# A change to a kernel

A Trainium2 kernel in raw Bass. Each change is traced through the code before it is run; then its result is given, and at the end why.

## The inputs

From the reference program:

~~~python
D_MODEL = 2048
BATCH = 1
SEQ = 256
DEPTH = 1
CHUNK = 64
D_CONV = 1024
CONV_WIDTH = 31
N_HEADS = 16
HEAD_DIM = 64
D_ATTN = N_HEADS * HEAD_DIM
IDX_HEADS = 16
IDX_DIM = 64
TOPK_MAX = 256
Q_BLOCK = 128
N_BRANCH = 2
D_FF = -(-8 * D_MODEL // (3 * 256)) * 256
EPS = 1e-6
SZ_GLU = 2 * D_CONV
SZ_IQ = IDX_HEADS * IDX_DIM
SZ_GATE = N_BRANCH * D_MODEL
OFF_1 = SZ_GLU
OFF_2 = OFF_1 + D_ATTN
OFF_3 = OFF_2 + D_ATTN
OFF_4 = OFF_3 + D_ATTN
OFF_5 = OFF_4 + SZ_IQ
OFF_6 = OFF_5 + IDX_DIM
OFF_7 = OFF_6 + IDX_HEADS
D_IN = OFF_7 + SZ_GATE
MIX_WIDTH = D_MODEL
ATTN_WIDTH = MIX_WIDTH // 2
CONV_WIDTH_2 = MIX_WIDTH - ATTN_WIDTH
N_HEADS_2 = 8
HEAD_DIM_2 = ATTN_WIDTH // N_HEADS_2
QK_DIM = HEAD_DIM_2 // 2
CONV_K = 3
D_FF_2 = ((8 * D_MODEL + 3 * 256 - 1) // (3 * 256)) * 256
N_BUCKETS = 32
MAX_DISTANCE = 128
NORM_EPS = 1e-6
SUBLN_EPS = 1e-5
IN_COLS = 3 * ATTN_WIDTH + 3 * CONV_WIDTH_2
_drawn_inputs = setup_inputs
def setup_inputs(seed=0):
    out = dict(first_inputs(seed))
    for name, value in second_inputs(seed + 1).items():
        if name != "x":
            out[name + "_2"] = value
    return out
def setup_inputs(seed=0):
    import zlib
    import numpy as np
    out = dict(_drawn_inputs(seed))
    spreads = {}
    factors = {'b_conv_ln': 5.285,
     'g_post_ffn': 2.715,
     'lambda_q2_2': 8.0,
     'lambda_k2_2': 8.0,
     'lambda_q1_2': 8.0,
     'lambda_k1_2': 8.0,
     'subln_gain_2': 2.93}
    for name, (base, spread) in spreads.items():
        noise = np.random.default_rng([zlib.crc32(name.encode()), seed]).standard_normal(out[name].shape)
        drawn = base * np.exp(spread * noise) if base else spread * noise
        out[name] = __import__('jax').numpy.asarray(drawn.astype(out[name].dtype))
    for name, factor in factors.items():
        out[name] = (out[name] * factor).astype(out[name].dtype)
    return out
~~~

## The kernel

This version passes the check below. Parts that the changes do not touch are left out, as marked.

~~~python
import itertools
from collections import deque, namedtuple
import numpy as np
import concourse.bass as bass
from concourse import mybir
T = 256
D = 2048
KW = 31
FCUT = [(0, 24), (24, 20)]
NRAW = 4
ASIDE = {4: 0, 5: 1, 7: 2}
VEC1 = 112
NSPL = 4
AHEAD = 2
NAPART = 4
ACTK = 24
FIRST = [10, 11, 0, 2, 1, 3, 8, 4, 5, 6]
Unit = namedtuple("Unit", "kind src off kt n tag value")
# ... lines 19 to 25 stand in the diff
         4: Form((0, 0), ((0, 1), (0, 0)), 0, 1, ("A", 1, 1)),
         5: Form((0, 0), ((1, 0), (0, 0)), 1, 0, ("S", 0)),
         6: Form((0, 0), ((1, 1), (0, 0)), 1, 1, ("S", 1)),
         7: Form((1, 0), ((1, 1), (1, 0)), 1, 1, ("S", 2))}
# ... lines 30 to 33 left out
    at, out = 0, {}
# ... lines 35 to 54 left out
        self.before = None
        self.duo = False
class Plan:
    def __init__(self):
        self.units, self.pieces, self.chunks = [], [], []
        self.ada_at, self.mark = {}, {}
        self.later, self.owed, self.turn = [], 0.0, 0
# ... lines 62 to 68 stand in the diff
            self.ada_at.setdefault(len(self.pieces), []).append(len(self.units))
            self.units.append(Unit("ada", "w_ada", (tag[0] * 16 + tag[1]) * 128 * 2048, 4, 512, tag, self.ada_no[tag]))
    def chunk(self, kind, j, x, by, st=None, first=True, last=True, apart=False, evictions=2):
        if st is None:
            st = self.turn
            self.turn ^= 1
        ch = Chunk(kind, j, x, st, first, last, apart, by)
        ch.before = self.last_of.get(st) if first else None
        self.chunks.append(ch)
        if last:
            for _ in range(evictions):
                self.count[by] += 1
                ch.emptied.append(self.count[by])
            self.last_of[st] = ch
        return ch
    def mm(self, ch, src, off, kt, n, k0, share=0.0):
        for half in range(2):
# ... lines 86 to 88 left out
            self.pieces.append(Piece(len(self.units), half, h, n, ch, range(k0 + half * h, k0 + half * h + h), None, None))
        self.units.append(Unit("mm", src, off, kt, n, None, None))
        self.owed += share
        if self.owed >= 1:
            self.owed -= 1
            self.ada(self.later, 1)
    def three(self, chs, src, blocks):
        order = [(ch, half) for half in range(2) for ch in chs]
        for i, c in enumerate(blocks):
            for half in range(2):
# ... lines 99 to 101 left out
                self.pieces.append(Piece(len(self.units), half, 2, 512, ch, range(2 * h, 2 * h + 2), None, None))
            self.units.append(Unit("mm", src, c * 4 * 128 * 2048, 4, 512, None, None))
            yield i
    def cols(self, ch, src, c, kgs, nkg, share=0.0):
        for i, g in enumerate(kgs):
            self.mm(ch, src, (c * nkg + g) * 128 * 2048, 4, 512, 4 * i, share)
# ... lines 108 to 111 left out
    def duo(self, chs, srcs, nkg):
        def unit(side, g):
            src, c = srcs[side]
            self.in_duo.add(len(self.units))
            self.units.append(Unit("mm", src, (c * nkg + g) * 128 * 2048, 4, 512, None, None))
            return len(self.units) - 1
        star = {}
        rest = [[(g, half) for g in range(nkg) if g != STAR for half in range(2)] for _ in range(2)]
        loaded = {}
        for what in DUO:
            if what in FORMS:
                f = FORMS[what]
                ch, (side, half) = chs[f.side], f.raw
                for a in sorted({side, *(a for a, _ in f.add or ())}):
# ... lines 126 to 143 left out
def make_plan():
# ... lines 145 to 172 left out
    p.cols(p.chunk("v1", 0, "h", "ACT"), "w_in", 9, range(4), 4)
    p.here("ga")
    p.owed -= 1.5
    for j in range(4):
        p.cols(p.chunk("ga", j, "h", "ACT"), "w_in", 16 + j, range(4), 4, 0.5)
    p.here("gc")
    for j in range(4):
        p.cols(p.chunk("gc", j, "h", "ACT"), "w_in", 12 + j, range(4), 4, 0.65)
    p.here("attn")
    for j in range(4):
        p.cols(p.chunk("attn", j, "at", "DVE"), "w_attn_out", j, range(2), 2, 0.75)
    p.here("conv")
    for j in range(4):
        p.cols(p.chunk("conv", j, "ct", "DVE"), "w_conv_out", j, range(2), 2, 0.5)
    p.here("wo")
    for j in range(4):
        p.cols(p.chunk("wo", j, "mix", "DVE", apart=j == 3), "w_o", j, range(4), 4, 0.7)
# ... lines 190 to 195 left out
    for j in range(2):
        p.cols(p.chunk("k2", j, "g0", "ACT"), "w_in_2", 2 + j, range(4), 4)
    for j in range(2):
        p.cols(p.chunk("v2", j, "g0", "ACT"), "w_in_2", 4 + j, range(4), 4)
    p.here("conv2")
    for j in range(2):
        p.cols(p.chunk("gatec2", j, "g0", "ACT"), "w_in_2", 8 + j, range(4), 4)
        p.cols(p.chunk("hc2", j, "g0", "DVE"), "w_in_2", 10 + j, range(4), 4)
        p.cols(p.chunk("gateb2", j, "g0", "ACT"), "w_in_2", 6 + j, range(4), 4)
    p.here("out2")
    for c in (0, 2):
        two = []
        for d in range(2):
            two.append(p.chunk("out2a", c + d, "at2", None, last=False))
            p.cols(two[d], "w_out_2", c + d, range(2), 4)
# ... lines 211 to 217 stand in the diff
def plan_ffn(p, layer, ext):
# ... lines 219 to 228 stand in the diff
                chs = [p.chunk(kind, (layer, part, c), f"f{layer}", "DVE", st=st + i) for i, kind in enumerate(("gate", "up"))]
                p.duo(chs, [("w_gate" + ext, f0 // 4 + c), ("w_up" + ext, f0 // 4 + c)], 4)
                continue
            ch = p.chunk("gate", (layer, part, c), f"f{layer}", "ACT")
            p.cols(ch, "w_gate" + ext, f0 // 4 + c, range(4), 4)
# ... lines 234 to 242 stand in the diff
        self.value = {s: i + 1 for i, s in enumerate(steps)}
        self.n = 0
    def __call__(self, *step):
        return self.sem, self.value[step if len(step) > 1 else step[0]]
    def one(self, *step):
        self.n += 1
        assert self(*step)[1] == self.n, (step, self.n)
        return self.sem, 1
class Waits:
    def __init__(self, engine):
        self.engine, self.passed = engine, {}
    def wait_ge(self, sem, value):
        if self.passed.get(sem.name, 0) < value:
            self.passed[sem.name] = value
            self.engine.wait_ge(sem, value)
class Lane:
    def __init__(self):
        self.jobs, self.n = [], 0
    def begin(self, slot, job):
        self.n += 1
        self.jobs.append([slot, self.n, job])
    def slot(self, s):
        for job in sorted(j for j in self.jobs if j[0] <= s):
# ... lines 266 to 268 left out
            except StopIteration:
                self.jobs.remove(job)
def build(nc, A):
# ... lines 272 to 281 left out
    P = make_plan()
    M = P.mark
    NP = len(P.pieces)
# ... lines 285 to 287 left out
    raw = [sb(f"raw{i}", [4, 512]) for i in range(NRAW)]
# ... lines 289 to 292 left out
    GT = sb("GT", [D])
# ... lines 294 to 309 left out
    def at(name, off, shape, dt=f32):
        return nc.alloc_sbuf_tensor_at(name, [128] + shape, dt, offset=P0 + off)
    qT = at("qT", 0, [8, T])
    kT = at("kT", 8192, [8, T])
    CTh = at("CTh", 0, [8, T], f32r)
    CTl = at("CTl", 8192, [8, T], f32r)
# ... lines 316 to 323 left out
    ATh = at("ATh", 50176, [8, T], f32r)
    ATl = at("ATl", 58368, [8, T], f32r)
# ... lines 326 to 339 left out
    stg = [at(f"stg{i}", 75776 + 2048 * i, [512]) for i in range(6)]
    SG = at("SG", 75776, [2, 512])
    FT = at("FT", 75776 + 4096, [4, T])
# ... lines 343 to 360 stand in the diff
    GROW = at("GROW", 75776 + 2048 * 6, [128])
    assert P0 + 75776 + 2048 * 6 + 512 <= nc.sbuf_usable_end
    bank = [nc.alloc_psum_tensor(f"bank{i}", [128, 512], f32) for i in range(6)]
# ... lines 364 to 366 left out
    def cols(n):
        spare[0] += n
        assert spare[0] <= 256
        return STT[:, spare[0] - n:spare[0]]
    ss1, rr1, eps1 = cols(2), cols(2), cols(1)
    m8 = [[cols(8) for _ in range(2)] for _ in range(2)]
    att_mx, att_sm, att_rc = [[[cols(4) for _ in range(2)] for _ in range(2)] for _ in range(3)]
    rr_res = [cols(2) for _ in range(4)]
    rr_mod = cols(2)
    xx, xm_sum, mm_sum, lin = [cols(2) for _ in range(4)]
    xm, mm = cols(8), cols(8)
# ... lines 378 to 381 left out
    def r32(ap):
        return ap.bitcast(f32)
# ... lines 384 to 386 left out
        return slice(j * 512, j * 512 + 512)
    def tk(t):
        return slice(t * 128, t * 128 + 128)
# ... lines 390 to 396 stand in the diff
    x_in = [S(f"x{i}_in") for i in range(2)]
    hi_done, lo_done, pe_done, pe_t0, hi_used = [S(n) for n in ("hi_done", "lo_done", "pe_done", "pe_t0", "hi_used")]
    emptied = {"ACT": S("act_emptied"), "DVE": S("dve_emptied")}
    ada_done = S("ada_done")
    def steps(name, items):
        return Steps(nc, name, items)
# ... lines 403 to 452 left out
    res_dve = [steps("res0_dve", ["sum0", "mean0", "inv0", "xsum0", "msum0", "lin0", "quad0", (0, 0), "minv0", "xs0",
# ... lines 454 to 458 left out
    res_dve.append(steps("res3_dve", ["sum0", "mean0", "inv0", (0, 0), (1, 0), "sum1", "mean1", (2, 0), "inv1", *TQ[3:]]))
    res_act = [
# ... lines 461 to 473 left out
    part_act = [steps(f"part{n}_act", list(R(4, 16))) for n in R(3)]
# ... lines 475 to 478 left out
    add_done = S("add_done")
    s_act = {n: steps(f"s{n}_act", ["hi"]) for n in DUOS}
    s_dve = {n: steps(f"s{n}_dve", [*"abcdefghij", "lo"]) for n in DUOS}
    held = {n: steps(f"held{n}", [(p, c, HELD[k]) for p, c in d_items for k in DUO if k in HELD]) for n in DUOS}
    silu = {n: steps(f"silu{n}", [(p, c, t) for p, c in d_items for t in R(2)]) for n in DUOS}
    upm = {n: steps(f"upm{n}", [(p, c, t) for p, c in d_items for t in R(2)]) for n in DUOS}
    f_turn = [steps(f"f{n}_turn", [(p, c, i) for p, c in f_items for i in R(16)]) for n in R(2)]
    f_act = [steps(f"f{n}_act", f_items) for n in R(2)]
    f_dve = [steps(f"f{n}_dve", f_items) for n in R(2)]
# ... lines 488 to 503 left out
    ends = {ch.p1: ch for ch in P.chunks if ch.last}
    aparts = [ch for ch in P.chunks if ch.apart]
    final = {"wo": 0, "out2c": 2}
    last_of = dict(zip((ch.p1 for ch in aparts), range(4)))
    def chunk_of(kind, j):
        return next(ch for ch in P.chunks if ch.kind == kind and ch.j == j and ch.last)
    def empty(kind, j, t):
        ch = chunk_of(kind, j)
        return emptied[ch.by], ch.emptied[t]
    def summed(ch, t):
        if ch.apart and t == 0:
            return pe_t0, aparts.index(ch) + 1
        return pe_done, ch.p1 + 1
# ... lines 517 to 528 stand in the diff
                place[i] = pinned[-1]
            else:
# ... lines 531 to 539 stand in the diff
        turns[i] = len(got) + 1
        freed_by[i] = got[-1] if got else None
        got.append(i)
    def flat(i):
        b = aside[ASIDE[i]] if i in ASIDE else raw[place[i]]
        return b[:, :, :].rearrange("p a b -> p (a b)")
    def landing(i):
        return (aside_in[ASIDE[i]], 16) if i in ASIDE else (raw_in[place[i]], 16 * turns[i])
    def raw_of(unit, half):
        return flat(unit)[:, half * 1024:half * 1024 + 1024]
    adds = [p for p in range(NP) if P.pieces[p].add]
    add_no = {p: i + 1 for i, p in enumerate(adds)}
    closing = {}
    for p in range(NP):
        pc = P.pieces[p]
# ... lines 555 to 557 left out
    def piece_aps(p):
        pc = P.pieces[p]
        n = pc.kt * pc.n
        return flat(pc.unit)[:, pc.half * n:pc.half * n + n], high_of(p)[:, 0:n], low_of(p)[:, 0:n]
    b2a = next(ch for ch in reversed(P.chunks) if ch.kind == "out2a")
    homes = []
    for b, oh, ol, read in ((M["ffn00"], 0, 24576, M["wo"]), (M["in2"], 0, 24576, aparts[1].p0 + 4), (M["ffn10"], 50176, 58368, b2a.p1 + 1)):
        for i in R(2):
            homes.append((b + i, at(f"home_h{b}_{i}", oh + 4096 * i, [1024], f32r), at(f"home_l{b}_{i}", ol + 4096 * i, [1024], f32r), read))
    home = {p: (hi, lo, read) for p, hi, lo, read in homes}
    def high_of(p):
        return home[p][0] if p in home else whi[p % NSPL]
# ... lines 570 to 577 stand in the diff
        elif x == "at":
            w.wait_ge(*att_act[0]("hi", k // 2))
            w.wait_ge(*att_act[1]("hi", k // 2))
        elif x == "ct":
# ... lines 582 to 584 left out
        elif x == "f0" and k < 4:
            w.wait_ge(*q0_dve[0]("hi", k // 2 * 2, t))
        elif x in ("g0", "f1") and k < 4:
            w.wait_ge(*q0_act[1 if x == "g0" else 2](k, t))
        elif x == "f0":
            w.wait_ge(*part_act[0](k))
        elif x == "g0":
            w.wait_ge(*part_act[1](k))
        elif x == "f1":
            w.wait_ge(*part_act[2](k))
        elif x == "at2":
            w.wait_ge(*dif_act[0](f"hi{k // 4}"))
            w.wait_ge(*dif_act[1](f"hi{k // 4}"))
        elif x == "ct2":
# ... lines 599 to 601 left out
    def wait_lo(w, x, k, t):
# ... lines 603 to 607 left out
        elif x == "ct":
# ... lines 609 to 611 left out
        elif x == "f0" and k < 4:
            w.wait_ge(*q0_dve[0]("lo", t))
        elif x in ("g0", "f1") and k < 4:
            w.wait_ge(*q0_dve[1 if x == "g0" else 2]("lo", k, t))
        elif x == "f0":
# ... lines 617 to 621 left out
        elif x == "at2":
            w.wait_ge(*dif_dve[0](f"lo{k // 4}"))
            w.wait_ge(*dif_dve[1](f"lo{k // 4}"))
        elif x == "ct2":
            w.wait_ge(*c2_dve("lo", k // 2 * 2))
        else:
            w.wait_ge(*f_dve[int(x[1])](int(x[2]), k // 4))
# ... lines 629 to 632 left out
    def tj_ready(name, t):
        if name == "qi0":
            return empty("first0", 3, t)
        if name == "k4":
            return empty("k1", 0, t)
        if name in ("u0", "u4"):
            return u_dve(int(name == "u4"), t)
        return empty("part", (3, {"qi4": 1, "q0": 7, "q4": 8, "k0": 9}[name]), t)
    TJ_SLOT = [63, 64, 65, 66, 71, 72, 75, 76, 77, 78, 79, 80, 81, 82, 83, 91, 92]
    SEL0 = M["kiwi"] + 4
    ATT0 = M["kiwi"] + 20
    CONV0 = 78
    SUM0 = 163
    def conv_slot(n):
# ... lines 647 to 653 stand in the diff
        return bank[4 + 2 * t + c // 2][:, c % 2 * 128:c % 2 * 128 + 128]
    DIF0 = M["conv2"] - 12
    def part_banks(q):
        return bank[4 + 2 * (q % 2)], bank[5 + 2 * (q % 2)]
# ... lines 658 to 661 left out
    def turn_slot(n, part, c):
        last = c == FCUT[part][1] // 4 - 1
        end = chunk_of("up", (n, part, c)).p1
        return end + (2 if last or n not in DUOS else 7), 4 if last else 2
    def rows_of(n, j, t):
        if n == 0:
            return empty("wo", j, t)
        if n == 2:
            return empty("out2c", j, t)
        return times[n](j, t)
    def sync(e):
        w = Waits(e)
        def load(i):
            u = P.units[i]
            if i not in ASIDE and freed_by[i] is not None:
                o = freed_by[i]
                old = P.units[o]
                if old.kind == "mm":
                    w.wait_ge(hi_done, final_piece[o] + 1)
# ... lines 681 to 688 stand in the diff
                landing(i)[0], 16)
        for t in R(2):
            e.dma_start(X[:, t, :], A["x"][tk(t), :]).then_inc(x_in[t], 16)
        for i in R(len(P.units)):
# ... lines 693 to 697 left out
        for t in R(2):
            for q in R(4):
                w.wait_ge(*res_dve[3](q, t))
# ... lines 701 to 704 left out
    for p in R(NP):
        for unit in [P.pieces[p].unit, *(a for a, _ in P.pieces[p].add or ())]:
# ... lines 707 to 711 left out
    def in_order(s):
        ch = P.pieces[s].chunk
        return not (s in starts or s - 1 in starts or ch.kind == "kiwi" or ch.apart and s > ch.p1 - NAPART)
    uses = list(itertools.accumulate(int(in_order(s)) for s in R(NP)))
    def tensor(e):
# ... lines 717 to 722 left out
        def piece(s):
# ... lines 724 to 728 left out
            pc = P.pieces[s]
# ... lines 730 to 735 left out
            if s == ch.p0 and ch.duo:
                w.wait_ge(*part_act[2 * ch.j[0]](15))
                w.wait_ge(*(g_dve[2](15) if ch.j[0] else m_dve("lo", 14)))
            if ch.kind == "kiwi":
# ... lines 740 to 750 left out
                i.then_inc(pe_done, 1)
# ... lines 752 to 755 left out
            if ch.apart and s == ch.p1:
                half(s, 0).then_inc(pe_t0, 1)
                for p in R(s - NAPART + 1, s + 1):
                    half(p, 1).then_inc(pe_done, 1)
# ... lines 760 to 768 left out
            one_pass(s, 2, 0, 1).then_inc(pe_done, 1)
        def form(s):
# ... lines 771 to 794 left out
            i.then_inc(pe_done, 1)
# ... lines 796 to 819 left out
        def first_quarter(n, t):
# ... lines 821 to 831 left out
            w.wait_ge(*(res_dve[n](0, t) if n else res_dve[0](f"xs{t}")))
# ... lines 833 to 836 left out
        def begin(n):
            a = (B0, B1, B2)[n]
            b = a + 1
            ch = P.pieces[a].chunk
# ... lines 841 to 858 left out
            one_pass(a, 1, 1).then_inc(pe_done, 1)
            one_pass(b, 1, 1).then_inc(pe_done, 1)
# ... lines 861 to 879 left out
        def gate_row(n):
            w.wait_ge(*gr_dve(n))
            w.wait_ge(*pro_pool("ident"))
# ... lines 883 to 888 stand in the diff
            yield 1
        def bias_rows():
            w.wait_ge(rb_in, 32)
# ... lines 892 to 894 left out
        def t_job(n):
# ... lines 896 to 898 left out
            if TJ[n] == "ki":
                w.wait_ge(*empty("kiwi", 0, 0))
# ... lines 901 to 910 left out
        def select():
            w.wait_ge(*tj_act("qi4", 1))
            w.wait_ge(*tj_act("ki"))
            w.wait_ge(*empty("part", (3, 9), 1))
# ... lines 915 to 924 left out
        def attend(t):
# ... lines 926 to 929 left out
            for g in R(4):
# ... lines 931 to 951 left out
                w.wait_ge(*empty("part", (3, 6), t))
                w.wait_ge(*empty("v1", 0, t))
# ... lines 954 to 985 left out
        def quarter(n, q):
# ... lines 987 to 991 left out
            else:
                w.wait_ge(*part_act[n](7))
                w.wait_ge(*(g_dve[n](7) if n else m_dve("lo", 6)))
            for t in R(2):
                w.wait_ge(*(res_dve[n](q, t) if n else xs_act(q, t)))
# ... lines 997 to 1008 left out
        def t2_job(i):
# ... lines 1010 to 1012 left out
            else:
                w.wait_ge(*g_dve[1](11))
                w.wait_ge(*part_act[1](11))
            if name == "u":
                w.wait_ge(*empty("hc2", j, t))
                src = stg[2 + t]
            else:
                w.wait_ge(*empty("gateb2", j, t))
# ... lines 1021 to 1023 left out
        def differ(t):
# ... lines 1025 to 1027 left out
            w.wait_ge(*part_act[1](15))
            for g in R(4):
# ... lines 1030 to 1054 left out
                for j in R(2):
                    if g >= 2 * j:
                        w.wait_ge(*empty("v2", j, 1))
# ... lines 1058 to 1111 left out
    def scalar(e):
# ... lines 1113 to 1116 left out
        def split(p):
# ... lines 1118 to 1121 left out
            if p in home:
                w.wait_ge(pe_done, home[p][2])
            elif p >= NSPL:
# ... lines 1125 to 1127 left out
                else:
                    w.wait_ge(pe_done, p - NSPL + 1)
# ... lines 1130 to 1132 left out
        def evict(ch, ts=R(2)):
            for t in ts:
# ... lines 1135 to 1181 left out
                elif ch.kind == "gate" and not ch.duo:
                    n, part, c = ch.j
                    w.wait_ge(*summed(ch, t))
                    if n:
                        w.wait_ge(*res_dve[2](f"minv{t}"))
# ... lines 1187 to 1189 left out
                elif ch.kind == "down" and ch.j[1] == 0:
                    n, _, j = ch.j
                    w.wait_ge(*summed(ch, t))
                    w.wait_ge(*res_dve[2 * n](3, 1))
                    copy(FO[:, t, cs(j)], B[:, :]).then_inc(emptied["ACT"], 1)
                elif ch.kind == "down":
                    n, _, j = ch.j
                    w.wait_ge(emptied["DVE"], ch.emptied[t])
                    i = 2 * j + t
                    w.wait_ge(*f_dve[n](1, 4))
# ... lines 1200 to 1204 left out
                elif ch.kind in ("q2", "k2", "gateb2", "gatec2"):
                    w.wait_ge(*summed(ch, t))
                    w.wait_ge(*res_dve[1](f"minv{t}"))
# ... lines 1208 to 1216 left out
                elif ch.kind == "v2":
                    w.wait_ge(*summed(ch, t))
                    w.wait_ge(*res_dve[1](f"minv{t}"))
                    e.activation(VV[:, t, cs(ch.j)], B[:, :], ACT.Identity, scale=RR[:, t:t + 1]).then_inc(
                        emptied["ACT"], 1)
        def hold(p):
# ... lines 1223 to 1226 left out
            w.wait_ge(pe_done, p + 1)
            before = d_items.index((part, c)) - 1
            if before < 0:
                w.wait_ge(*res_dve[2 * n](3, 1))
                w.wait_ge(*rows_of(2 * n, 3, 1))
            elif i >= 2:
                w.wait_ge(*upm[n](*d_items[before], i - 2))
            copy(SNP[:, i, :], bank[2 * pc.chunk.st + FORMS[pc.form].t][:, :]).then_inc(*held[n].one(part, c, name))
        def gates(n, part, c):
            for t in R(2):
                w.wait_ge(*empty("gate", (n, part, c), t))
                gate_free(n, part, c)
                if n:
                    w.wait_ge(*res_dve[2](f"minv{t}"))
# ... lines 1241 to 1243 left out
        def forms_high(n):
            w.wait_ge(*s_dve[n]("j"))
            copy(SH[:, :, :], S32[:, :, :]).then_inc(*s_act[n].one("hi"))
# ... lines 1247 to 1273 left out
        def u_tanh(j, t):
            g = PART[2 + 2 * j][:, t, :]
            w.wait_ge(*empty("part", (3, 3 + 2 * j), t))
# ... lines 1277 to 1301 left out
        def attend(t):
            nk = 128 * (t + 1)
            bs = [bank[7]] if t == 0 else [bank[6], bank[5]]
            for g in R(4):
# ... lines 1306 to 1323 left out
                copy(ATh[:, 2 * g:2 * g + 2, tk(t)], tri(bs[0][:, 0:256], 2)).then_inc(*att_act[t].one("hi", g))
# ... lines 1325 to 1346 left out
        def conv_act():
# ... lines 1348 to 1356 left out
            for c in R(8):
# ... lines 1358 to 1361 left out
                copy(CTh[:, c, :], cv[:, c, :]).then_inc(*cv_act.one("hi", c))
# ... lines 1363 to 1373 left out
        def gate_row(n):
            w.wait_ge(*gr_pe(n))
            if n:
                w.wait_ge(grow_out, 16)
            copy(GROW[0:16, :], bank[4][0:16, 0:128]).then_inc(*gr_act.one(n))
            w.wait_ge(*gr_act(n))
# ... lines 1380 to 1386 stand in the diff
                w.wait_ge(*cv_dve(KW - 1, 1, 0))
            w.wait_ge(grow_out, 16 * (n + 1))
            e.dma_start(GPB[:, :], A["grow"][n].partition_broadcast(128)).then_inc(row_in, 16)
# ... lines 1390 to 1395 left out
        def root(n, ap, after, name):
            w.wait_ge(*after)
            e.activation(ap, ap, ACT.Sqrt).then_inc(*res_act[n].one(name))
        def res_square(n, q, t):
            w.wait_ge(*res_dve[n](q, t))
# ... lines 1401 to 1403 left out
            w.wait_ge(*(res_act[n](*QT[j - 2]) if j >= 2 else sq_act[n](3, 1)))
            w.wait_ge(*sq_act[n](2, 1))
            square(stg[4 + j % 2][:, :], X[:, t, cs(q)], SUMS[:, 8 * k + 4 * t + q:8 * k + 4 * t + q + 1]).then_inc(
                *res_act[n].one(q, t))
        res_sq = [0, 0, 0, 0]
        def row_squares(j, t):
            w.wait_ge(*rows_of(0, j, t))
# ... lines 1411 to 1439 left out
        def gain_hi(n, t, *blocks):
            for c in blocks:
                w.wait_ge(*q0_pe[n](t))
                w.wait_ge(pe_done, B1 if n == 1 else M["out2"])
# ... lines 1444 to 1472 left out
        def scaled(q):
            for t in R(2):
                w.wait_ge(*res_dve[0](q, t))
                w.wait_ge(*res_dve[0](f"xs{t}"))
# ... lines 1477 to 1482 left out
        def modulated(q):
            bs = part_banks(q)
            for i, c in enumerate(R(4 * q, 4 * q + 4, 2)):
                w.wait_ge(*part_pe[0](c))
                for j in R(2):
                    w.wait_ge(pe_done, B0)
                    e.activation(HTh[:, c + j, :], bs[i][:, j * T:j * T + T], ACT.Identity, bias=MB[:, 1, c + j:c + j + 1],
                                 scale=MA[:, 1, c + j:c + j + 1]).then_inc(*part_act[0].one(c + j))
# ... lines 1491 to 1499 left out
        def norm_gained(n):
            gain = "g3" if n == 1 else "g4"
            for q in R(4):
                bs = part_banks(q)
                for i, c in enumerate(R(4 * q, 4 * q + 4, 2) if q else ()):
                    w.wait_ge(*part_pe[n](c))
                    w.wait_ge(pe_done, B1 if n == 1 else M["out2"])
                    for j in R(2):
                        e.activation(HTh[:, c + j, :], bs[i][:, j * T:j * T + T], ACT.Identity,
                                     scale=vec(gain, c + j)).then_inc(*part_act[n].one(c + j))
# ... lines 1510 to 1516 left out
        def turned(n, part, c):
            w.wait_ge(*f_turn[n](part, c, 15))
            if c == 0:
                w.wait_ge(pe_done, M[f"ffn{n}{part}"])
            copy(ACTh[:, 4 * c:4 * c + 4, :], FT[:, :, :]).then_inc(*f_act[n].one(part, c))
# ... lines 1522 to 1528 left out
        def differ(t):
            nk = 128 * (t + 1)
            b = {k: bank[dif_bank(t, k)] for k in ("TR", "PV", "OT0", "OT1")}
            for g in R(4):
# ... lines 1533 to 1548 left out
                if g == 0:
                    w.wait_ge(*res_dve[1](3, 1))
# ... lines 1551 to 1560 left out
            for g in R(2):
                w.wait_ge(*dif_dve[t](f"ev{g}"))
                copy(ATh[:, 4 * g:4 * g + 4, tk(t)], tri(stg[t][:, :], 4)).then_inc(*dif_act[t].one(f"hi{g}"))
# ... lines 1564 to 1568 left out
        def conv2_act():
# ... lines 1570 to 1574 left out
            for c in R(0, 8, 2):
                w.wait_ge(*c2_dve("norm", c + 1))
                copy(pair(CTh, c), cv2[:, c:c + 2, :].rearrange("p a b -> p (a b)")).then_inc(*c2_act.one("hi", c))
# ... lines 1578 to 1583 left out
        for _ in sqrt_table():
# ... lines 1585 to 1595 left out
        for _ in first_h(0):
# ... lines 1597 to 1666 left out
    def vector(e):
        w = Waits(e)
        lane = Lane()
        M_, A_, S_ = ALU.mult, ALU.add, ALU.subtract
        def stt(dst, a, s, b, op0, op1):
            return e.scalar_tensor_tensor(dst, a, s, b, op0, op1)
        def low(p):
            src, hi, lo = piece_aps(p)
            if p in home:
                w.wait_ge(pe_done, home[p][2])
            elif p >= NSPL:
                w.wait_ge(pe_done, p - NSPL + 1)
            w.wait_ge(hi_done, p + 1)
            e.tensor_tensor(lo, src, r32(hi), S_).then_inc(lo_done, 1)
        def ada(i):
            which, c = P.units[i].tag
            layer = which // 3
# ... lines 1684 to 1704 left out
        def lambda_full():
            w.wait_ge(vec2_in, 16)
            w.wait_ge(*pro_act("exp"))
            e.tensor_tensor(LC[:, 5:6], LC[:, 3:4], LC[:, 2:3], S_).then_inc(*pro_dve.one("lam2"))
# ... lines 1709 to 1712 left out
        def first_h(g):
# ... lines 1714 to 1722 left out
            for c in HG[g]:
                w.wait_ge(*fh_act(c))
                w.wait_ge(*fh_dve("h", c))
                e.tensor_tensor(HTl[:, c, :], xT[:, c, :], r32(HTh[:, c, :]), S_).then_inc(*fh_dve.one("lo", c))
            yield 1
        def times_row(n, j, t, src):
            w.wait_ge(row_in, 16 * (n + 1))
            w.wait_ge(*sq_act[n](j, t))
            if n in (0, 2):
                dst = (FO if n == 0 else FO2)[:, t, cs(j)]
                if n == 0:
                    w.wait_ge(pe_done, M["conv"])
# ... lines 1735 to 1745 left out
        def evict(ch, ts=R(2)):
            for t in ts:
                B = bank[2 * ch.st + t][:, :]
                if ch.kind == "part" and ch.j[0]:
# ... lines 1750 to 1752 left out
                    w.wait_ge(*empty("part", (j - 1, n), t))
                    e.tensor_tensor(VV[:, t, 0:512] if (j, n) == (3, 6) else pt, B, pt, A_).then_inc(emptied["DVE"], 1)
                elif ch.kind == "attn":
                    w.wait_ge(*summed(ch, t))
                    w.wait_ge(*empty("ga", ch.j, t))
                    stt(MIX[:, t, cs(ch.j)], MIX[:, t, cs(ch.j)], 1.0, B, A_, M_).then_inc(emptied["DVE"], 1)
                elif ch.kind == "conv":
                    w.wait_ge(*summed(ch, t))
                    w.wait_ge(*empty("gc", ch.j, t))
                    stt(GC[:, t, cs(ch.j)], GC[:, t, cs(ch.j)], 1.0, B, A_, M_).then_inc(emptied["DVE"], 1)
                    w.wait_ge(emptied["DVE"], ch.emptied[t])
                    w.wait_ge(*empty("attn", ch.j, t))
# ... lines 1765 to 1774 left out
                elif ch.kind == "up":
# ... lines 1776 to 1779 left out
                    if n:
                        w.wait_ge(*res_dve[2](f"minv{t}"))
# ... lines 1782 to 1785 left out
                elif ch.kind == "down" and ch.j[1]:
                    n, _, j = ch.j
                    w.wait_ge(*summed(ch, t))
                    w.wait_ge(*empty("down", (n, 0, j), t))
                    e.tensor_tensor(FO[:, t, cs(j)], B, FO[:, t, cs(j)], A_).then_inc(emptied["DVE"], 1)
                elif ch.kind == "hc2":
                    w.wait_ge(*summed(ch, t))
                    w.wait_ge(*empty("gatec2", ch.j, t))
                    stt(stg[2 + t][:, :], B, RR[:, t:t + 1], stg[2 + t][:, :], M_, M_).then_inc(emptied["DVE"], 1)
            if ch.kind == "up" and ch.duo:
                n, part, c = ch.j
                for t in R(2):
                    sg = SG[:, t, :]
                    w.wait_ge(*silu[n](part, c, t))
                    w.wait_ge(*empty("up", ch.j, t))
# ... lines 1801 to 1804 left out
                    m.then_inc(*upm[n].one(part, c, t))
# ... lines 1806 to 1811 left out
        def u_mul(j, t):
            a, g = PART[1 + 2 * j][:, t, :], PART[2 + 2 * j][:, t, :]
            w.wait_ge(*u_act(j, t))
            w.wait_ge(*empty("part", (3, 2 + 2 * j), t))
# ... lines 1816 to 1854 left out
        def attend(t):
# ... lines 1856 to 1860 left out
            for g in R(4):
# ... lines 1862 to 1875 left out
                e.tensor_tensor(ATl[:, 2 * g:2 * g + 2, tk(t)], tri(bs[0][:, 0:256], 2),
                                r32(ATh[:, 2 * g:2 * g + 2, tk(t)]), S_).then_inc(*ad.one("lo", g))
# ... lines 1878 to 1887 left out
        def conv():
# ... lines 1889 to 1910 left out
            for hf in R(2):
                e.tensor_tensor(halves[hf], halves[hf], mean, S_).then_inc(*cv_dve.one("centre", hf))
# ... lines 1913 to 1922 left out
            for c in R(8):
                w.wait_ge(*cv_act("hi", c))
                e.tensor_tensor(CTl[:, c, :], cv[:, c, :], r32(CTh[:, c, :]), S_).then_inc(*cv_dve.one("lo", c))
                if c % 2:
                    yield 1
        def mix_t(j, t):
            hs = slice(4 * j, 4 * j + 4)
            w.wait_ge(*mt_act(j, t))
            stt(HTl[:, hs, tk(t)], tri(bank[6 + t][:, :], 4), 0.5, r32(HTh[:, hs, tk(t)]), M_, S_).then_inc(
# ... lines 1932 to 1938 left out
        def add(n, q, t):
            src = (FO, FO, FO2, FO)[n]
            w.wait_ge(*res_dve[n](f"inv{t}"))
            w.wait_ge(*rows_of(n, q, t))
            if n == 0:
                w.wait_ge(x_in[t], 32)
            else:
                w.wait_ge(*res_dve[n - 1](q, t))
            stt(X[:, t, cs(q)], src[:, t, cs(q)], rr_res[n][:, t:t + 1], X[:, t, cs(q)], M_, A_).then_inc(
                *res_dve[n].one(q, t))
        def mean(n, out, k, t, after, name):
# ... lines 1950 to 1952 left out
            w.wait_ge(*res_dve[n](f"{name}sum{t}"))
            e.tensor_scalar(out, out, 1.0 / D, EPS, M_, A_).then_inc(*res_dve[n].one(f"{name}mean{t}"))
        def inverse(n, out, t, name):
            w.wait_ge(*res_act[n](f"{name}root{t}"))
            e.reciprocal(out, out).then_inc(*res_dve[n].one(f"{name}inv{t}"))
        def cross(j, t):
            w.wait_ge(*rows_of(0, j, t))
# ... lines 1960 to 1997 left out
        def scaled(t):
            inverse(0, rr_mod[:, t:t + 1], t, "m")
            w.wait_ge(*res_dve[0](f"minv{t}"))
            w.wait_ge(*res_dve[0](0, t))
# ... lines 2002 to 2005 left out
        def high(t, *blocks):
            src = tri(stg[2 + t][:, :], 4)
            for c in blocks:
                w.wait_ge(*q0_act[0](c + 1, t))
                w.wait_ge(pe_done, B0)
                e.tensor_copy(HTh[:, c:c + 2, tk(t)], src[:, c:c + 2, :]).then_inc(*q0_dve[0].one("hi", c, t))
        def rest(n, t, *blocks):
            if n == 0:
                w.wait_ge(*q0_dve[0]("hi", 2, t))
                e.tensor_tensor(HTl[:, 0:4, tk(t)], tri(stg[2 + t][:, :], 4), r32(HTh[:, 0:4, tk(t)]), S_).then_inc(
                    *q0_dve[0].one("lo", t))
            for c in blocks:
                w.wait_ge(*q0_act[n](c // 2 * 2 + 1, t))
                stt(HTl[:, c, tk(t)], q0_block(c, t), vec("g3" if n == 1 else "g4", c),
                    r32(HTh[:, c, tk(t)]), M_, S_).then_inc(*q0_dve[n].one("lo", c, t))
# ... lines 2021 to 2058 left out
                rest(n, 1, 0, 1, 2, 3)
        def forms_left(n):
            q = 4 * STAR
            (h00, l00), (h01, l01), (h10, l10), (h11, l11) = [
# ... lines 2063 to 2069 stand in the diff
                    ("a", s1, h10, h11, A_, None), ("b", s3, h00, h10, S_, None), ("c", s1, s1, l10, A_, "a"),
                    ("d", s3, s3, l00, A_, "b"), ("e", s1, s1, l11, A_, "c"), ("f", s3, s3, l10, S_, "d"),
                    ("g", s2, s1, h00, S_, "e"), ("h", s2, s2, l00, S_, "g"), ("i", s4, h01, s2, S_, "h"),
                    ("j", s4, s4, l01, A_, "i")):
                if after:
                    w.wait_ge(*d(after))
                e.tensor_tensor(out, a, b, op).then_inc(*d.one(name))
# ... lines 2077 to 2082 stand in the diff
            (ua, ha), (ub, hb) = P.pieces[p].add
            dst = raw_of(P.pieces[p].unit, P.pieces[p].half)
            arrived(w, ua)
            arrived(w, ub)
            if add_no[p] > 1:
                w.wait_ge(add_done, add_no[p] - 1)
            e.tensor_tensor(dst, raw_of(ua, ha), raw_of(ub, hb), S_).then_inc(add_done, 1)
        def pieces_ahead(s):
            for p in ahead(s):
                if s >= 0:
                    for i in P.ada_at.get(p, ()):
                        ada(i)
                    if s == 2:
                        for _ in first_h(1):
# ... lines 2097 to 2100 left out
        def norm_modulated():
# ... lines 2102 to 2104 left out
            for q in R(1, 4):
                bs = part_banks(q)
                for i, c in enumerate(R(4 * q, 4 * q + 4, 2)):
                    sg = stg[c // 2 % 4]
                    w.wait_ge(*part_act[0](c + 1))
# ... lines 2110 to 2119 left out
                    e.tensor_tensor(pair(HTl, c), sg[:, :], r32(pair(HTh, c)), S_).then_inc(*m_dve.one("lo", c))
# ... lines 2121 to 2124 left out
        def norm_gained(n):
# ... lines 2126 to 2131 left out
            for q in R(1, 4):
                bs = part_banks(q)
                for i, c in enumerate(R(4 * q, 4 * q + 4, 2)):
                    w.wait_ge(*part_act[n](c + 1))
                    for j in R(2):
                        stt(HTl[:, c + j, :], bs[i][:, j * T:j * T + T], vec(gain, c + j), r32(HTh[:, c + j, :]), M_,
                            S_).then_inc(*g_dve[n].one(c + j))
# ... lines 2139 to 2144 left out
            for t in R(2):
                mean(n, RR[:, 2 * n - 2 + t:2 * n - 1 + t], 4 + n, t, res_act[n](3, t), "m")
            for t in R(2):
                inverse(n, RR[:, 2 * n - 2 + t:2 * n - 1 + t], t, "m")
        def turned(n, part, c, ops):
            before = f_items.index((part, c)) - 1
            for t in R(2):
                w.wait_ge(*(upm[n](part, c, t) if n in DUOS and (part, c) in d_items else empty("up", (n, part, c), t)))
            if before >= 0:
                w.wait_ge(*f_act[n](*f_items[before]))
                w.wait_ge(*f_dve[n](*f_items[before]))
# ... lines 2156 to 2161 left out
            for i in R(16):
                f, k = slice(32 * (i // 4), 32 * (i // 4) + 32), slice(32 * (i % 4), 32 * (i % 4) + 32)
                src = SG[k, :, :].rearrange("p t (b c) -> p t b c", b=4)[:, :, :, f]
                dst = FT[f, :, :].rearrange("p b (t c) -> p t b c", t=2)[:, :, :, k]
                e.transpose(dst, src).then_inc(*f_turn[n].one(part, c, i))
                if i % ops == ops - 1:
                    yield 1
# ... lines 2169 to 2175 stand in the diff
                w.wait_ge(*empty(name + "2", j, t))
            for i in R(16):
                f, k = slice(32 * (i // 4), 32 * (i // 4) + 32), slice(32 * (i % 4), 32 * (i % 4) + 32)
                src = QK2[name, j][k, :, :].rearrange("p t (b c) -> p t b c", b=4)[:, :, :, f]
# ... lines 2180 to 2183 left out
        def differ(t):
# ... lines 2185 to 2219 left out
            for g in R(2):
# ... lines 2221 to 2226 left out
                hs = slice(4 * g, 4 * g + 4)
                e.tensor_tensor(ATl[:, hs, tk(t)], tri(stg[t][:, :], 4), r32(ATh[:, hs, tk(t)]), S_).then_inc(
                    *dd.one(f"lo{g}"))
                yield 1
        def pad2():
            w.wait_ge(pe_done, B1)
# ... lines 2233 to 2261 left out
            e.tensor_tensor(sq[:, c0, :], sq[:, c0, :], sq[:, c0 + 1, :], A_).then_inc(*c2_dve.one("one", c0))
            yield 1
        def conv2():
# ... lines 2265 to 2273 left out
            for c in R(0, 8, 2):
                w.wait_ge(*c2_act("hi", c))
                e.tensor_tensor(pair(CTl, c), cv2[:, c:c + 2, :].rearrange("p a b -> p (a b)"), r32(pair(CTh, c)),
                                S_).then_inc(*c2_dve.one("lo", c))
# ... lines 2278 to 2289 left out
        for _ in first_h(0):
# ... lines 2291 to 2354 left out
    def gpsimd(e):
# ... lines 2356 to 2360 left out
        w.wait_ge(pe_done, 2)
# ... lines 2362 to 2366 left out
        w.wait_ge(pe_done, M["k1"])
# ... lines 2368 to 2370 left out
        w.wait_ge(pe_done, B1)
# ... lines 2372 to 2440 left out
~~~

## The check

Each version is built for the chip and then run in the instruction-level simulator with its race detector on. The run must end, and the outputs must be finite and agree with the reference within bounds. A version can fail by a data race, a semaphore race, a deadlock, NaN or inf, wrong values, a read of memory that it has not written, or a refusal by the build. The simulator fills memory that was never written with NaN and refuses most reads of bytes that still belong to an earlier tile.

## Change 1, to the kernel above

~~~diff
--- before.py
+++ after.py
@@ -19,7 +19,7 @@
 Piece = namedtuple("Piece", "unit half kt n chunk ks form add")
 Form = namedtuple("Form", "raw add side t left")
 STAR = 1
-DUOS = (1,)
+DUOS = (0, 1)
 FORMS = {1: Form((0, 0), None, 1, 1, ("A", 0, 0)),
          2: Form((0, 1), None, 0, 0, ("A", 0, 1)),
          3: Form((1, 1), None, 1, 0, ("S", 3)),
@@ -62,7 +62,7 @@
         self.ada_no = {}
         self.count = {"ACT": 0, "DVE": 0}
         self.last_of = {}
-        self.stars, self.in_duo, self.extra = set(), set(), None
+        self.stars, self.in_duo, self.first_unit = set(), set(), {}
     def ada(self, queue, n):
         for tag in [queue.pop(0) for _ in range(min(n, len(queue)))]:
             self.ada_no[tag] = len(self.ada_no) + 1
@@ -211,7 +211,6 @@
         for d in range(2):
             ch = p.chunk("out2c", c + d, "ct2", "DVE", st=two[d].st, first=False, apart=c + d == 3)
             p.cols(ch, "w_out_2", c + d, range(2, 4), 4)
-    p.extra = len(p.units)
     plan_ffn(p, 1, "_2")
     p.here("end")
     return p
@@ -219,10 +218,12 @@
     for part, (f0, fn) in enumerate(FCUT):
         p.here(f"ffn{layer}{part}")
         for c in range(fn // 4):
+            if c == int(layer == 0 and part == 0):
+                p.first_unit[f"ffn{layer}{part}"] = len(p.units)
             if part == 0 and c == 0:
                 chs = [p.chunk("gate", (layer, 0, 0), f"f{layer}", "ACT"), p.chunk("up", (layer, 0, 0), f"f{layer}", "DVE")]
                 p.two(chs, [("w_gate" + ext, 0), ("w_up" + ext, 0)], 4)
-                p.owed += 1.0
+                p.owed = 0.0
                 continue
             if layer in DUOS:
                 st = 2 * ((c + part) % 2)
@@ -234,9 +235,10 @@
             ch = p.chunk("up", (layer, part, c), f"f{layer}", "DVE")
             p.cols(ch, "w_up" + ext, f0 // 4 + c, range(4), 4, 0.25)
         p.here(f"down{layer}{part}")
+        p.first_unit[f"down{layer}{part}"] = len(p.units)
         for j in range(4):
             ch = p.chunk("down", (layer, part, j), f"a{layer}{part}", "DVE" if part else "ACT", apart=part == 1 and j == 3)
-            p.cols(ch, "w_down" + ext, j, range(f0 // 4, (f0 + fn) // 4), 11, 0.25)
+            p.cols(ch, "w_down" + ext, j, range(f0 // 4, (f0 + fn) // 4), 11, 0.67)
 class Steps:
     def __init__(self, nc, name, steps):
         self.sem = nc.alloc_semaphore(name)
@@ -343,18 +345,20 @@
     QK2 = {("q", 0): at("Q20", 75776, [2, 512]), ("q", 1): at("Q21", 75776 + 4096, [2, 512]),
            ("k", 0): at("K20", 75776 + 8192, [2, 512]), ("k", 1): at("K21", 71680, [2, 512])}
     ACTh = at("ACTh", 0, [ACTK, T], f32r)
-    ACTl = at("ACTl", 24576, [ACTK, T], f32r)
+    ACTl = [at("ACTl0", 24576, [ACTK, T], f32r), at("ACTl1", 20480, [20, T], f32r)]
     FO = at("FO", 50176, [2, D])
     FO2 = at("FO2", 16384, [2, D])
     GPB = at("GPB", 66560, [D])
     SNP = at("SNP", 66560, [4, 512])
     SH = nc.alloc_sbuf_tensor_at("SH", [128, 4, T], f32r, offset=pr_at)
-    S32 = at("S32", 75776 + 2048 * 4, [4, T])
+    S32 = at("S32", 66560 + 4096, [4, T])
     SL = at("SL", 75776 + 2048 * 4, [4, T], f32r)
     u2T = at("u2T", 32768, [8, 2 + T])
     BT = at("BT", 41984, [8, 256])
     CB = GT
-    raw.append(GT[:, :].rearrange("p (a b) -> p a b", a=4))
+    raw += [GT[:, :].rearrange("p (a b) -> p a b", a=4), at("rawa", 50176, [4, 512]), at("rawb", 58368, [4, 512]),
+            at("rawc", 40960, [4, 512])]
+    LENT = {4: ("ffn10", None), 5: ("ffn00", "down00"), 6: ("ffn00", "down00"), 7: ("ffn01", "down01")}
     cv2 = GT[:, :].rearrange("p (c t) -> p c t", c=8)
     MIX = X
     RR = SUMS[:, 56:60]
@@ -390,7 +394,7 @@
     def pair(ap, c):
         return ap[:, c:c + 2, :].rearrange("p a b -> p (a b)")
     S = nc.alloc_semaphore
-    raw_in = [S(f"raw{i}_in") for i in range(NRAW + 1)]
+    raw_in = [S(f"raw{i}_in") for i in range(len(raw))]
     aside_in = [S(f"aside{i}_in") for i in range(len(ASIDE))]
     vec_in, vec2_in, lam_in, c_in, row_in, grow_out, rb_in, rd_out, scr_in, bt_in, out_done = [
         S(n) for n in ("vec_in", "vec2_in", "lam_in", "c_in", "row_in", "grow_out", "rb_in", "rd_out", "scr_in", "bt_in", "out_done")]
@@ -517,12 +521,18 @@
     def ada_of(which, c):
         return ada_done, P.ada_no[(which, c)]
     place, turns, freed_by = {}, {}, {}
-    free, pinned, holder = deque(range(NRAW)), deque(), [[] for _ in range(NRAW + 1)]
+    free, pinned, holder = deque(range(NRAW)), deque(), [[] for _ in raw]
     for i in range(len(P.units)):
         if i in ASIDE:
             continue
-        if i == P.extra:
-            free.append(NRAW)
+        if pinned and i not in P.in_duo:
+            free.extendleft(reversed(pinned))
+            pinned.clear()
+        for r, (since, until) in LENT.items():
+            if i == P.first_unit[since]:
+                free.append(r)
+            if until and i == P.first_unit[until]:
+                free.remove(r)
         if i in P.stars:
             if len(pinned) < 2:
                 pinned.append(free.popleft())
@@ -531,9 +541,6 @@
                 place[i] = pinned[0]
                 pinned.rotate(-1)
         else:
-            if pinned and i not in P.in_duo:
-                free.extendleft(reversed(pinned))
-                pinned.clear()
             place[i] = free[0]
             free.rotate(-1)
         got = holder[place[i]]
@@ -570,8 +577,8 @@
     def low_of(p):
         return home[p][1] if p in home else wlo[p % NSPL]
     XS = {"h": (HTh, HTl), "g0": (HTh, HTl), "f0": (HTh, HTl), "f1": (HTh, HTl), "mix": (HTh, HTl), "at": (ATh, ATl),
-          "at2": (ATh, ATl), "ct": (CTh, CTl), "ct2": (CTh, CTl), "a00": (ACTh, ACTl), "a01": (ACTh, ACTl),
-          "a10": (ACTh, ACTl), "a11": (ACTh, ACTl)}
+          "at2": (ATh, ATl), "ct": (CTh, CTl), "ct2": (CTh, CTl), "a00": (ACTh, ACTl[0]), "a01": (ACTh, ACTl[1]),
+          "a10": (ACTh, ACTl[0]), "a11": (ACTh, ACTl[1])}
     def wait_hi(w, x, k, t):
         if x == "h":
             w.wait_ge(*fh_act(k))
@@ -647,7 +654,7 @@
         return CONV0 + 4 * n // 3 if n < 11 else SEL0 + 14 + 31 * (n - 11) // 25
     WIDE = M["kiwi"]
     JOIN = AHEAD + 2
-    GT_SLOT = [M["conv"] + 6, M["down01"] - 2]
+    GT_SLOT = [M["conv"] + 6, M["down01"] + 1]
     B0, B1, B2, B3 = M["ffn00"], M["in2"], M["ffn10"], M["end"]
     starts = {B0: 0, B1: 1, B2: 2}
     def q0_block(c, t):
@@ -681,8 +688,10 @@
                     w.wait_ge(lo_done, final_piece[o] + 1)
                 else:
                     w.wait_ge(ada_done, old.value)
-            elif place.get(i) == NRAW:
-                w.wait_ge(pe_done, M["ffn10"])
+            elif place.get(i) in (4, 7):
+                w.wait_ge(pe_done, M[LENT[place[i]][0]])
+            elif place.get(i) in (5, 6):
+                w.wait_ge(*res_dve[0](3, 1))
             n = u.kt * u.n
             src = A[u.src]
             e.dma_start(flat(i)[:, 0:n], bass.AP(src.tensor, src.offset + u.off, [[n, 128], [1, n]])).then_inc(
@@ -883,6 +892,7 @@
             if n:
                 w.wait_ge(*part_act[0](11))
                 w.wait_ge(*m_dve("lo", 10))
+                w.wait_ge(*empty("gate", (0, 1, 4), 0))
             else:
                 w.wait_ge(*xt_act(12))
             e.transpose(bank[4][0:16, 0:128], GTC[:, n, :], ident[:, :]).then_inc(*gr_pe.one(n))
@@ -1380,7 +1390,7 @@
             e.dma_start(A["grow"][n].rearrange("(c p) -> c p", p=128), GROW[0:16, :]).then_inc(grow_out, 16)
             yield 2
             if n:
-                w.wait_ge(*res_dve[0](3, 1))
+                w.wait_ge(*upm[0](1, 4, 1))
             else:
                 for t in R(2):
                     w.wait_ge(*att_dve[t]("l3", 3))
@@ -2063,7 +2073,8 @@
                 [r32(x[:, q + 2 * h:q + 2 * h + 2, tk(t)]) for x in (HTh, HTl)] for t in R(2) for h in R(2)]
             s1, s2, s3, s4 = [tri(S32[:, i, :], 2) for i in R(4)]
             d = s_dve[n]
-            w.wait_ge(*res_act[2 * n](3, 1) if n else part_act[0](15))
+            w.wait_ge(*res_dve[2 * n](3, 1))
+            w.wait_ge(*rows_of(2 * n, 3, 1))
             w.wait_ge(*(g_dve[2](7) if n else m_dve("lo", 6)))
             w.wait_ge(*part_act[2 * n](7))
             for name, out, a, b, op, after in (
@@ -2077,6 +2088,7 @@
                 if name in "bdfhj":
                     yield 1
             w.wait_ge(*s_act[n]("hi"))
+            w.wait_ge(*res_act[2](3, 1) if n else part_act[0](15))
             e.tensor_tensor(SL[:, :, :], S32[:, :, :], r32(SH[:, :, :]), S_).then_inc(*d.one("lo"))
             yield 1
         def join(p):
@@ -2169,7 +2181,7 @@
             yield 1
             hs = slice(4 * c, 4 * c + 4)
             w.wait_ge(*f_act[n](part, c))
-            e.tensor_tensor(ACTl[:, hs, :], FT[:, :, :], r32(ACTh[:, hs, :]), S_).then_inc(*f_dve[n].one(part, c))
+            e.tensor_tensor(ACTl[part][:, hs, :], FT[:, :, :], r32(ACTh[:, hs, :]), S_).then_inc(*f_dve[n].one(part, c))
             yield 1
         def turned2(name, j, ops):
             for t in R(2):
~~~

### Trace

1. The diff, hunk by hunk.
- `DUOS = (0, 1)`: layer 0 now takes the seven-form path, so `s_act`, `s_dve`, `held`, `silu` and `upm` gain an entry for 0.
- `first_unit` replaces `extra`: unit indices for `ffn..` and `down..`.
- `owed = 0.0`, and down shares go from 0.25 to 0.67: where the ada units fall.
- `ACTl` becomes two buffers; part 1 moves to offset 20480.
- `S32` moves from stg 4-5 to 70656, inside SNP/GPB.
- `rawa`, `rawb`, `rawc` are added over FO and old ACTl space, with `LENT` and three semaphores.
- Raw allocation: pinned buffers are released earlier in the loop; buffers are lent and taken back.
- `GT_SLOT[1]` moves to `down01 + 1`.
- `load` gets new first-use waits.
- `gate_row` gets a PE wait on the gate chunk (0,1,4) and an ACT wait on `upm[0](1,4,1)`.
- `forms_left`: new waits in front, and the old one moves in front of the SL write.

2. Byte map, relative to P0. ACTh in part 0 is 0..24576 and ACTl[0] is 24576..49152. In part 1, ACTh has 20 blocks, 0..20480, and ACTl[1] is 20480..40960. rawc is 40960..49152, rawa 50176..58368, rawb 58368..66560. FO is 50176..66560. SNP and GPB are 66560..74752, S32 is 70656..74752, SL is 83968..88064. Part 1 thus fits ACTh, ACTl[1] and rawc side by side.

3. Can ACTl[1] be written while down00 still reads ACTh blocks 20-23 or ACTl[0]? At c = 0 `turned` on ACT waits `w.wait_ge(pe_done, M[f"ffn{n}{part}"])`, which is the end of down00. The DVE write follows `w.wait_ge(*f_act[n](part, c))`. That closes it, in layer 1 too.

4. Does the `in2` home overwrite ACTl[1] too early? `home_l` is 24576..28672 and 28672..32768, with threshold `aparts[1].p0 + 4`. Those bytes are now ACTl[1] blocks 4-7 and 8-11. `aparts[1]` is down01 j = 3: five units, ten pieces of two blocks, p0..p0+9. A count of p0+4 covers blocks 0-7 only; blocks 8-11 are read by pieces p0+4 and p0+5. The printed threshold is therefore too small for the second home.

5. Step 4 needs the waits made before it on the same queue. `lo_done` is a plain counter and consumers wait for `p + 1`, so `low` runs in piece order. `low(p0+9)` is an ordinary split and waits `pe_done >= p - NSPL + 1 = p0 + 6`. This means pieces through p0+5, blocks 0-11, are done. in2 is p0+10, so `low(in2+1)` comes after that wait on DVE. The apart pieces are only p0+6..p0+9, blocks 12-19, above byte 32768. The overlap is ordered, exactly at the limit. `home_h`, 0..8192, still holds ACTh blocks 0-7.

6. rawc. First load: `holder[7]` is empty, so `freed_by` is None and the wait is `pe_done >= M["ffn01"]`. All down00 reads of ACTl[0] blocks 16-23 are then over. It leaves `free` at down01, and u2T and BT (32768 and up) come into use only in the second block, where the printed `pad2` starts with `w.wait_ge(pe_done, B1)`. Closed.

7. rawa and rawb over FO. Residual 0 reads FO in `add(0, q, t)`; the load waits `res_dve[0](3, 1)`, whose count includes all eight adds. FO is next written by the down00 eviction, after `summed`. PE reaches that only after the hi and lo of every earlier piece, so the reads of rawa and rawb by splits and joins are over. Closed.
Can SP block for ever there? Units ahead of first_unit["ffn00"] include all of gate/up c = 0, whose later k blocks need quarter 3 of the residual. So the residual finishes without any unit behind the blocked load. No cycle in the printed lines.

8. Allocation. At first_unit["down00"] the unit is an ordinary mm and not in `in_duo`, so the moved block returns pinned buffers before `free.remove(5)` and `free.remove(6)`. The same holds at down01 for 7. With both stars pinned, ffn00 has six buffers, ffn01 five, and layer 1 five as before. `raw_in` and `holder` are sized by `len(raw)` = 8. Buffer 4 enters at the unit where `extra` pointed. No ValueError.

9. Ada count. Before: shares for 1 + 5 + 6 + 5 = 17 from the start of ffn0 to down01. Now: down00 has 4 chunks of 6 units, 24 * 0.67 = 16.08, so 16. A gate vector is 16 units. The modulation vectors must come before ffn00, so at most about 16 should remain. The last falls at the end of down00, before the gate row at down01 + 1. The queue contents at that point are in left-out lines; the numbers agree.

10. `gate_row(1)` and bank 4. The last duo is part 1, c = 4: st = 2 * ((4 + 1) % 2) = 2, so gate holds banks 4-5 and up 6-7. The transpose writes `bank[4][0:16, 0:128]`, t = 0 of gate. The added `empty("gate", (0, 1, 4), 0)` orders it after the eviction. Down chunks take st 0/1, banks 0-3. `first_quarter(1)` waits on `res_dve[1]`, which follows the t = 0 sums of all down01 chunks and so all `upm` and `silu`. Closed.
On the other side, duo pieces of layer 0 wait `part_act[0](15)` and `m_dve("lo", 14)`, so `part_banks` 4-7 are free.

11. GPB row 1 over SNP. The DMA waits `upm[0](1, 4, 1)`, the last duo item of layer 0, so SNP and S32 are dead. Its consumer `times_row(1)` waits `row_in` 32 no earlier than the end of the first down01 chunk, ten pieces in. The `upm` wait comes at about down01 + 3, after the up chunk has ended at down01 - 1. No cycle shows.

12. S32 over GPB and SNP. Before the first write, `res_dve[2 * n](3, 1)` and `rows_of(2 * n, 3, 1)` free GPB, the pair `hold` uses for the same bytes. SL stays on stg 4-5 and gets the former wait before its write. Do HTh blocks 4-7 stand? `part_act(7)` and `lo 6` cover them.
Can `hold` with i = 2 or 3 overwrite S32 before `forms_high` and "lo" have read it? It waits `pe_done` for its own piece. Any S form issued earlier on PE must have SH and SL, which are ready only after "hi" and "lo". Four of seven forms use S. DUO and HELD are left out, so this order is likely but unprinted.

13. Semaphores: three raw ones and five duo ones more. The Trainium skill gives 256 per core; the total cannot be formed from the printed lines, and the growth is small. No new operand type appears.

14. Weighing. The strongest suspicion, step 4, closes through `low(p0+9)` waiting for p0 + 6. The riskiest new access is S32 under SNP, where the PE dependence on SL is the ordering and part of it is unseen. The remaining risk is a race there, or a stall in the hidden layer-0 schedule. No printed line shows a fault, so the forecast is a pass.

Verdict before the run: it passes the check (chance of passing: 73 in 100).

### Result

The version passed the check. It also gave the right result on a Trainium2 chip.

## Why change 1 passed

A near version deadlocked:

~~~text
DeadlockException: Deadlock detected!
simulate(): machine quiescent with 14 timeline(s) still parked — deadlock:
  Core 0: SP waits for DVE, DVE waits for ACT, ACT waits for SP.
  Core 0: SP is stuck at I-632 (DMACopy, kernel.py:697): res0_dve (Sem178) is 24 and must be >= 26. DVE I-8089 (TensorScalarPtr, kernel.py:1682) would add 1, but comes 7 instructions after I-8078, where DVE is stuck; 1 more instruction would add to it.
  Core 0: DVE is stuck at I-8078 (TensorTensor, kernel.py:1690): hi_done (Sem124) is 234 and must be >= 235. ACT I-3112 (Activation, kernel.py:1126) w
~~~

From that version to this one:

~~~diff
--- before.py
+++ after.py
@@ -219,5 +219,5 @@
         p.here(f"ffn{layer}{part}")
         for c in range(fn // 4):
-            if c == 0:
+            if c == int(layer == 0 and part == 0):
                 p.first_unit[f"ffn{layer}{part}"] = len(p.units)
             if part == 0 and c == 0:
~~~

The weak point is the lending of `rawa` and `rawb`, which lie over `FO`. `load` fills them after `w.wait_ge(*res_dve[0](3, 1))`, and SP issues loads in unit order, so every later unit waits too. The residual must therefore finish without any unit from the first lent load on. The line that secures this is `if c == int(layer == 0 and part == 0):`, which lends the buffers only after all gate/up units of c = 0 have been placed.

The near version has `if c == 0:`. The c = 0 chunks are eight units, and `free.append(r)` puts the new buffers behind the four in rotation, so `rawa` likely falls to the fifth of them. The message shows SP at a DMACopy with `res0_dve` at 24, needing 26. DVE waits for `hi_done` 235, likely `low(234)`, with a residual step queued 7 instructions behind it. ACT, which splits, waits for SP. Engine program order closes the circle, because `low` of a c = 0 piece, which needs that piece's split on ACT, precedes the end of the residual on DVE.

In the passing version those units use buffers without that wait. The deciding rule comes from the code and the message: a load on an in-order queue must not wait for work that stands behind the use of that load, or of one queued after it.

The trace in hindsight. The forecast was right. Step 7 decided it: it asked whether SP can block there for ever, and closed it because the units ahead of `first_unit["ffn00"]` include all of gate/up c = 0. The near run confirms that boundary. Recounted: `low(p0+9)` waits for p0 + 6, which frees blocks 0-11; 24 * 0.67 gives 16 ada units; the semaphore growth is three and five. Step 9's remaining queue ("about 16") and step 12's PE order (DUO and HELD) rested on left-out lines; the passing run settles both for this schedule in the simulator, and the chip run gave the right result.

To carry over. When a prefetch buffer is lent over memory that a later step must first release, check that no load from the first lent one onward in that queue feeds work placed ahead of the releasing step on any engine.
